# A change to a kernel

A Trainium2 kernel in Tile for eight cores. Each change is traced through the code before it is run; then its result is given, and at the end why.

## The inputs

From the reference program:

~~~python
D_MODEL = 1024
BATCH = 1
SEQ = 256
DEPTH = 2
N_EVEN = (DEPTH + 1) // 2
N_ODD = DEPTH // 2
EPS = 1e-6
GRID_W = 64
MEM_LEN = 256
MEM_HEADS = 4
MEM_HEAD_DIM = 64
MEM_WIDTH = MEM_HEADS * MEM_HEAD_DIM
NA_HEADS = 12
NA_HEAD_DIM = 64
NA_WIDTH = NA_HEADS * NA_HEAD_DIM
NA_WIN_ROWS = 8
NA_WIN_COLS = 16
NA_QBLOCK = 16
NA_BAND = 32
GLA_HEADS = 4
GLA_DK = 96
GLA_DV = 192
GLA_KW = GLA_HEADS * GLA_DK
GLA_VW = GLA_HEADS * GLA_DV
GLA_GATE_RANK = 16
GLA_GATE_NORM = 16.0
GLA_CHUNK = 64
D_FF = 2816
N_EXPERTS = 8
TOP_K = 2
D_FF_EXPERT = 3584
MOE_BLOCK = 256
MIX_WIDTH = NA_WIDTH + MEM_WIDTH
EVEN_IN = 3 * NA_WIDTH + MEM_WIDTH
ODD_IN = 2 * GLA_KW + 2 * GLA_VW + 2 * GLA_GATE_RANK + MEM_WIDTH
kernel_name = "hybrid_natten_gla_moe_encoder"
_drawn_inputs = setup_float32
def setup_float32(seed: int = 0) -> dict:
    key = jax.random.key(0)
    ks = iter(jax.random.split(key, 32))
    D = D_MODEL
    def nrm(shape, scale):
        return scale * jax.random.normal(next(ks), shape, jnp.float32)
    def gain(shape):
        return 1.0 + nrm(shape, 0.02)
    return {
        "x": nrm((BATCH, SEQ, D), 1.0),
        "mem": nrm((BATCH, MEM_LEN, D), 1.0),
        "even_norm1": gain((N_EVEN, D)),
        "even_w_in": nrm((N_EVEN, D, EVEN_IN), D ** -0.5),
        "even_rpb": nrm((N_EVEN, NA_HEADS, 2 * NA_WIN_ROWS - 1, 2 * NA_WIN_COLS - 1), 0.2),
        "even_w_out": nrm((N_EVEN, MIX_WIDTH, D), MIX_WIDTH ** -0.5),
        "even_norm2": gain((N_EVEN, D)),
        "even_w_gate": nrm((N_EVEN, D, D_FF), D ** -0.5),
        "even_w_up": nrm((N_EVEN, D, D_FF), D ** -0.5),
        "even_w_down": nrm((N_EVEN, D_FF, D), D_FF ** -0.5),
        "odd_norm1": gain((N_ODD, D)),
        "odd_w_in": nrm((N_ODD, D, ODD_IN), D ** -0.5),
        "odd_w_gk_fwd": nrm((N_ODD, GLA_GATE_RANK, GLA_KW), GLA_GATE_RANK ** -0.5),
        "odd_b_gk_fwd": nrm((N_ODD, GLA_KW), 0.1),
        "odd_w_gk_bwd": nrm((N_ODD, GLA_GATE_RANK, GLA_KW), GLA_GATE_RANK ** -0.5),
        "odd_b_gk_bwd": nrm((N_ODD, GLA_KW), 0.1),
        "odd_g_norm": gain((N_ODD, GLA_DV)),
        "odd_w_out": nrm((N_ODD, MIX_WIDTH, D), MIX_WIDTH ** -0.5),
        "odd_norm2": gain((N_ODD, D)),
        "odd_w_router": nrm((N_ODD, D, N_EXPERTS), D ** -0.5),
        "odd_w_gate": nrm((N_ODD, N_EXPERTS, D, D_FF_EXPERT), D ** -0.5),
        "odd_w_up": nrm((N_ODD, N_EXPERTS, D, D_FF_EXPERT), D ** -0.5),
        "odd_w_down": nrm((N_ODD, N_EXPERTS, D_FF_EXPERT, D), D_FF_EXPERT ** -0.5),
        "mem_norm": gain((D,)),
        "w_mem_kv": nrm((D, 2 * MEM_WIDTH), D ** -0.5),
        "final_norm": gain((D,)),
    }
def setup_float32(seed=0):
    import zlib
    import numpy as np
    out = dict(_drawn_inputs(seed))
    spreads = {}
    factors = {'even_norm1': 2.964,
     'odd_b_gk_fwd': 17.678,
     'mem_norm': 8.0,
     'final_norm': 21.973,
     'even_norm2': 5.982,
     'odd_w_gk_fwd': 7.024,
     'odd_w_gk_bwd': 8.0,
     'odd_b_gk_bwd': 8.0,
     'odd_g_norm': 59.508,
     'odd_norm2': 8.0,
     'odd_norm1': 2.762}
    for name, (base, spread) in spreads.items():
        noise = np.random.default_rng([zlib.crc32(name.encode()), seed]).standard_normal(out[name].shape)
        drawn = base * np.exp(spread * noise) if base else spread * noise
        out[name] = __import__('jax').numpy.asarray(drawn.astype(out[name].dtype))
    for name, factor in factors.items():
        out[name] = (out[name] * factor).astype(out[name].dtype)
    return out
def setup_inputs():
    return {k: jnp.asarray(v).astype(jnp.bfloat16) for k, v in setup_float32(0).items()}
~~~

## The kernel

This version passes the check below. Parts that the changes do not touch are left out, as marked.

~~~python
from concourse import mybir
import concourse.bass as bass
import numpy as np
A = mybir.AluOpType
F = mybir.ActivationFunctionType
AX = mybir.AxisListType
bf = mybir.dt.bfloat16
f32 = mybir.dt.float32
i32 = mybir.dt.int32
hp = mybir.dt.float16
ALL = ("core_a", "core_b", "hbm")
GROUPS = [list(range(8))]
EPS = 1e-6
# ... lines 14 to 26 left out
def _const_table():
# ... lines 28 to 30 left out
    ident = np.eye(128)
# ... lines 32 to 36 left out
    first, second = (p < 64)[None, :], (p >= 64)[None, :]
    Mf = np.where(second, (row >= 64) & (row <= col), 0.0) - np.where(first, (row > col) & (row < 64), 0.0)
    Mb = np.where(first, (row >= col) & (row < 64), 0.0) - np.where(second, (row >= 64) & (row < col), 0.0)
    tf = np.concatenate([(row > col) * 1.0, Mf, (row <= col) * 1.0], 1) / 16
    tb = np.concatenate([(row >= col) * 1.0, Mb, (row < col) * 1.0], 1) / 16
    anti = ((c64[:, None] == c64[None, :]) & (p[:, None] % 64 + p[None, :] % 64 == 63)) * 1.0
    parts = dict(ident=ident, anti=anti, mask=mask, below=below, fwd=fwd, tf=tf, tb=tb)
# ... lines 44 to 49 left out
def kernel(tc, ins, outs):
    nc = tc.nc
    V, S, T, G, SP = nc.vector, nc.scalar, nc.tensor, nc.gpsimd, nc.sync
    import ml_dtypes
    table, offs = _const_table()
    ctab = nc.inline_tensor(table.astype(ml_dtypes.bfloat16), name="ctab")
    ds = bass.ds
# ... lines 57 to 60 left out
    with es:
        P = es.enter_context(tc.sbuf_pool(name="persist", bufs=1))
        pp = es.enter_context(tc.psum_pool(name="ps", bufs=1))
        def bank(dt=f32):
            n = 512 if dt == f32 else 1024
            return pp.tile([128, n], dt, name="b", tag="b", bufs=8)
        wg = P.tile([128, 8, 3584], bf, name="wg")
        wu = P.tile([128, 8, 3584], bf, name="wu")
        cst = P.tile([128, table.shape[1]], bf, name="cst")
        C = {k: cst[:, a:b] for k, (a, b) in offs.items()}
        ident = C["ident"]
        identh = P.tile([128, 128], hp, name="identh")
        idf = P.tile([128, 128], f32, name="idf")
        onesh = P.tile([128, 1], hp, name="onesh")
        ones16 = P.tile([128, 128], bf, name="ones16")
        ones = P.tile([128, 1], bf, name="ones")
        iota = P.tile([128, 256], bf, name="iota")
        epsc = P.tile([128, 1], f32, name="epsc")
        G.memset(onesh[:], 1.0)
        G.memset(ones[:], 1.0)
        G.memset(epsc[:], EPS)
        G.memset(ones16[:], 1.0 / 16)
        G.iota(iota[:], pattern=[[1, 256]], base=0, channel_multiplier=0, allow_small_or_imprecise_dtypes=True)
        EXP_LN, EXP_TANH = "natural_log_exp_and_others", "exp_and_others"
        def small(n, name, dt=f32):
            return P.tile([128, n], dt, name=name)
        def rsqrt(ss, n, mul, name, keep=False):
            x = small(n, name + "x")
            y = small(n, name + "y")
            V.tensor_scalar(x[:], ss, mul, EPS, op0=A.mult, op1=A.add)
            G.tensor_tensor(y[:], x[:], mhalf[:, 0:n], op=A.pow)
            return x if keep else None, y
        mhalf = small(2, "mhalf")
        G.memset(mhalf[:], -0.5)
        def rsqrt_act(ss, mul, name):
            x, y = small(2, name + "x"), small(2, name + "y")
            S.activation(x[:], ss, F.Ln, bias=epsc[:], scale=mul)
            S.activation(y[:], x[:], F.Exp, scale=-0.5)
            return y
        def exchange(dst, src, pattern, kind="repeat", then=()):
            with tc.collective(replica_groups=GROUPS, shared_outs=[dst], sems=1) as cc:
                (recv,) = cc.sems
                inc = cc.remote_dma_broadcast_einops(dst, src, remote_sem=recv, **{kind: pattern})
                for d in then:
                    tc.keep_in_program_order(G.memset(d, 0.0))
# ... lines 106 to 112 left out
        def gate_of(n):
            return [d[0:1, 0, 0:1] for d, _ in chunks[:n]]
        def load_chunks(n):
            for d, s_ in chunks[:n]:
                SP.dma_start(out=d, in_=s_)
            del chunks[:n]
        Ectx = contextlib.ExitStack()
        E = Ectx.enter_context(tc.sbuf_pool(name="early", bufs=1))
        E1ctx = contextlib.ExitStack()
        E1 = E1ctx.enter_context(tc.sbuf_pool(name="stage1", bufs=1))
        ordered.enter_context(tc.manual_schedule(engines={ET.PE, ET.DVE, ET.Activation, ET.SP}))
        x = ins["x"]
        mem = ins["mem"]
# ... lines 126 to 131 stand in the diff
        pidv = V.partition_id()
# ... lines 133 to 147 stand in the diff
        SP.dma_start(out=wkv[:, :, 64:128], in_=wmv[:, :, ds(jj * 64 + 256, 64)])
        w1 = wu[:, :, 2816:3584]
        win = ins["even_w_in"][0].rearrange("(k p) n -> p k n", p=128)
        SP.dma_start(out=w1[:, :, 0:256], in_=win[:, :, ds(jj * 192, 256)])
        SP.dma_start(out=w1[:, :, 256:512], in_=win[:, :, ds(jj * 192 + 768, 256)])
        bias = E1.tile([128, 3, 4, 64], bf, name="bias")
        rpb = ins["even_rpb"]
        for qr in range(2):
            for a_ in range(4):
                off = (jj * 45 + 7 - hf * 2 - qr + a_) * 31 - 48
                src = bass.AP(rpb, off, [[1, 64], [465, 3], [1, 64]])
                SP.dma_start(out=bias[qr * 64:(qr + 1) * 64, :, a_, :], in_=src)
        SP.dma_start(out=w1[:, :, 512:768], in_=win[:, :, ds(jj * 192 + 1536, 256)])
        SP.dma_start(out=w1[:, :, 192:256], in_=win[:, :, ds(jj * 64 + 2304, 64)])
        SP.dma_start(out=cst[:, 320:], in_=ctab[:, 320:])
        xo = E1.tile([128, 2, 128], bf, name="xo")
        SP.dma_start(out=xo[:], in_=x[0].rearrange("(t p) d -> p t d", p=128)[:, :, ds(pid * 128, 128)])
        wo1 = E.tile([128, 4, 2, 128], bf, name="wo1")
        w_o = ins["even_w_out"][0]
        SP.dma_start(out=wo1[:, :, 0, :], in_=w_o[0:768, :].rearrange("(j r) n -> r j n", j=4)[0:128])
        SP.dma_start(out=wo1[0:64, :, 1, :], in_=w_o[0:768, :].rearrange("(j r) n -> r j n", j=4)[128:192])
        SP.dma_start(out=wo1[64:128, :, 1, :], in_=w_o[768:1024, :].rearrange("(j r) n -> r j n", j=4))
        wgu = E.tile([128, 8, 704], bf, name="wgu")
        SP.dma_start(out=wgu[:, :, 0:352], in_=ins["even_w_gate"][0].rearrange("(k p) n -> p k n", p=128))
        SP.dma_start(out=wgu[:, :, 352:704], in_=ins["even_w_up"][0].rearrange("(k p) n -> p k n", p=128))
        wd = E.tile([128, 3, 1024], bf, name="wd")
        wdv = ins["even_w_down"][0]
        def load_down():
# ... lines 176 to 181 stand in the diff
            SP.dma_start(out=wi[:, :, 96:128], in_=woin[:, :, 2304:2336])
            SP.dma_start(out=wi[:, :, 0:96], in_=woin[:, :, ds(jj * 96 + 384, 96)])
            SP.dma_start(out=wi[:, :, 128:224], in_=woin[:, :, ds(jj * 96, 96)])
            SP.dma_start(out=wi[:, :, 224:288], in_=woin[:, :, ds(jj * 64 + 2336, 64)])
        def load_odd1():
            SP.dma_start(out=wi[:, :, 288:384], in_=woin[:, :, ds(pid * 96 + 1536, 96)])
            SP.dma_start(out=wi[:, :, 384:640], in_=woin[:, :, ds(jj * 192 + 768, 256)])
        wgk = E.tile([128, 192], bf, name="wgk")
        G.memset(wgk[96:128, :], 0.0)
        bgk = E.tile([128, 192], bf, name="bgk")
        gnb = E.tile([128, 96], bf, name="gnb")
        wo2 = E.tile([128, 8, 128], bf, name="wo2")
        w_o2 = ins["odd_w_out"][0]
        wr = P.tile([128, 8], bf, name="wr")
        g4own = P.tile([128, 1], bf, name="g4own")
        gfin = P.tile([128, 128], bf, name="gfin")
        def load_odd2():
            SP.dma_start(out=wgk[96:112, 0:96], in_=ins["odd_w_gk_fwd"][0][:, ds(jj * 96, 96)])
            SP.dma_start(out=wgk[112:128, 96:192], in_=ins["odd_w_gk_bwd"][0][:, ds(jj * 96, 96)])
            SP.dma_start(out=bgk[:, 0:96], in_=ins["odd_b_gk_fwd"][0, ds(jj * 96, 96)].partition_broadcast(128))
            SP.dma_start(out=bgk[:, 96:192], in_=ins["odd_b_gk_bwd"][0, ds(jj * 96, 96)].partition_broadcast(128))
            SP.dma_start(out=gnb[:], in_=ins["odd_g_norm"][0, ds(hf * 96, 96)].partition_broadcast(128))
            SP.dma_start(out=wo2[0:96], in_=w_o2[0:768, :].rearrange("(r p) n -> p r n", p=96))
            SP.dma_start(out=wo2[96:128], in_=w_o2[768:1024, :].rearrange("(r p) n -> p r n", p=32))
            SP.dma_start(out=wr[:], in_=ins["odd_w_router"][0][ds(pid * 128, 128), :])
            SP.dma_start(out=g4own[:], in_=ins["odd_norm2"][0, ds(pid * 128, 128)].unsqueeze(1))
            SP.dma_start(out=gfin[:], in_=ins["final_norm"][ds(pid * 128, 128)].partition_broadcast(128))
        zz = E.tile([128, 512], bf, name="zz")
        G.memset(zz[:], 0.0)
        def warm(n):
            b = bank()
            for _ in range(n):
                T.matmul(b[:], zz[:, 0:128], zz[:], start=True, stop=True)
        warm(6)
        pg = bank(bf)
        gT = P.tile([128, 40], f32, name="gT")
        T.transpose(pg[:, 0:40], graw[:], ident[0:40, 0:40])
        sx, smm = small(2, "sx"), small(2, "smm")
        ux = E1.tile([128, 2, 1024], hp, name="ux")
        um = E1.tile([128, 2, 1024], hp, name="um")
        S.activation(ux[:, 0, :], x_sb[:, 0, :], F.Square, accum_out=sx[:, 0:1])
        V.tensor_copy(identh[:], ident)
        V.scalar_tensor_tensor(ux[:, 1, :], x_sb[:, 1, :], 1.0, x_sb[:, 1, :], op0=A.mult, op1=A.mult, accum_out=sx[:, 1:2])
        rx = rsqrt_act(sx[:], 1.0 / 1024, "rx")
        for t in range(2):
            S.activation(um[:, t, :], mem_sb[:, t, :], F.Square, accum_out=smm[:, t:t + 1])
        rm = rsqrt_act(smm[:], 1.0 / 1024, "rm")
# ... lines 229 to 253 stand in the diff
        kT = E1.tile([128, 2, 256], hp, name="kT")
        v1 = E1.tile([128, 2, 192], hp, name="v1")
# ... lines 256 to 277 stand in the diff
            o = sc[u % 2][:, (u // 2) * 256:(u // 2) * 256 + 256]
            if u < 3:
                T.matmul(o, C["anti"], bias[:, u].rearrange("p a k -> p (a k)"), start=True, stop=False)
                T.matmul(o, qT[lo:lo + 64, ti, :], kT[lo:lo + 64, ti, :], start=False, stop=True)
            else:
                T.matmul(o, qT[64:128, 1, :], kmT[64:128, :], start=True, stop=True)
        LO, TI = (0, 64, 0, 64), (0, 0, 1, 1)
        nmx, sm, rc = small(4, "nmx"), small(4, "sm"), small(4, "rc")
        Pm = E1.tile([128, 4, 256], hp, name="Pm")
        PT = E1.tile([128, 4, 2, 128], hp, name="PT")
        def soft(u):
            s_ = sc[u % 2][:, (u // 2) * 256:(u // 2) * 256 + 256]
            V.tensor_reduce(nmx[:, u:u + 1], s_, axis=AX.X, op=A.max, negate=True)
            S.activation(Pm[:, u, :], s_, F.Exp, bias=nmx[:, u:u + 1], scale=1.0, accum_out=sm[:, u:u + 1])
        def norm_p(u):
            V.reciprocal(rc[:, u:u + 1], sm[:, u:u + 1])
            V.tensor_scalar(Pm[:, u, :], Pm[:, u, :], rc[:, u:u + 1], None, op0=A.mult)
        score(0)
        score(1)
        score(2)
# ... lines 298 to 303 stand in the diff
                T.matmul(pv[:, t * 192:(t + 1) * 192], uT[:, k, t * 128:(t + 1) * 128], w1[:, k, 512:704], start=k == 0, stop=k == 7)
        pkm = bank()
        for k in range(8):
            T.matmul(pkm[64:128, 0:256], wkv[:, k, 0:64], memT[:, k, :], start=k == 0, stop=k == 7)
# ... lines 308 to 311 left out
        for t in range(2):
            for k in range(8):
                T.matmul(pvm[:, t * 64:(t + 1) * 64], memT[:, k, t * 128:(t + 1) * 128], wkv[:, k, 64:128], start=k == 0, stop=k == 7)
        S.activation(v1[:].rearrange("p a b -> p (a b)"), pv[:, 0:384], F.Copy)
        S.copy(vm[:].rearrange("p a b -> p (a b)"), pvm[:, 0:128])
        G.tensor_copy(vmo[:], vm[:, :, ds(G.snap(G.partition_id() % 2) * 32, 32)])
        ptr = [bank(hp), bank(hp)]
        for u in range(4):
# ... lines 320 to 323 left out
            if u % 2:
                (S.copy, V.tensor_copy)[u // 2](PT[:, u - 1:u + 1].rearrange("p u a b -> p (u a b)"), ptr[u // 2][:, 0:512])
# ... lines 326 to 331 left out
        mix1 = E1.tile([128, 256], hp, name="mix1")
        V.tensor_copy(mix1[:], po[:, 0:256])
        ev1 = E.tile([128, 8, 256], hp, name="ev1", tag="ev", bufs=2)
        exchange(ev1[:], mix1[:], "R p f -> S p R f", then=[wi[0:1, 0, 96:97]])
        load_odd0()
        G.tensor_copy(idf[:], ident)
# ... lines 338 to 343 stand in the diff
        for j in range(4):
            for ft in range(2):
                T.matmul(ph[:, 0:256].rearrange("p (t f) -> p t f", t=2), wo1[:, j, ft, :],
                         ev1[:, 2 * j:2 * j + 2, ft * 128:(ft + 1) * 128], start=False, stop=(j == 3 and ft == 1))
        h1 = P.tile([128, 256], f32, name="h1", tag="hA")
        h1b = E.tile([128, 256], hp, name="h1b")
        S.copy(h1b[:], ph[:, 0:256])
        V.tensor_copy(h1[:], ph[:, 0:256])
        ev2 = E.tile([128, 8, 256], hp, name="ev2", tag="ev", bufs=2)
        exchange(ev2[:], h1b[:], "R p f -> S p R f", then=[wd[0:1, 0, 0:1]])
# ... lines 354 to 360 stand in the diff
        S.preload_act_table_set(EXP_TANH)
        def stat_T(ev, name):
            sq = E2.tile([128, 8, 256], hp, name="sqT", tag="big", bufs=2)
            V.tensor_tensor(sq[:, 0:5, :], ev[:, 0:5, :], ev[:, 0:5, :], op=A.mult)
            S.activation(sq[:, 5:8, :], ev[:, 5:8, :], F.Square)
            b = bank()
            for t in range(2):
                for k in range(8):
                    T.matmul(b[:, t:t + 1], sq[:, k, t * 128:(t + 1) * 128], onesh[:], start=k == 0, stop=k == 7)
            return b
        pgt = [bank(), bank()]
# ... lines 372 to 380 stand in the diff
            T.matmul(put[1][:, 0:352], ev2[:, k, 128:256], wguh[:, k, 352:704], start=k == 0, stop=k == 7)
        r2h, r2c = small(2, "r2h"), small(2, "r2c")
        V.tensor_scalar(r2h[:], r2[:], 0.5, None, op0=A.mult)
        V.tensor_tensor(r2c[:], r2h[:], r2[:], op=A.mult)
        hT = E2.tile([128, 3, 256], hp, name="hT")
        for t in range(2):
            th = E2.tile([128, 352], f32, name="th", tag="th", bufs=2)
            hid = E2.tile([128, 352], hp, name="hid", tag="hid", bufs=2)
            S.activation(th[:], pgt[t][:, 0:352], F.Tanh, scale=r2h[:, t:t + 1])
            V.scalar_tensor_tensor(th[:], th[:], 1.0, pgt[t][:, 0:352], op0=A.add, op1=A.mult)
            V.scalar_tensor_tensor(hid[:], put[t][:, 0:352], r2c[:, t:t + 1], th[:], op0=A.mult, op1=A.mult)
            b = bank(hp)
            T.transpose(b[:, 0:128], hid[:, 0:128], identh[:])
            T.transpose(b[:, 128:256], hid[:, 128:256], identh[:])
# ... lines 395 to 400 stand in the diff
            b = bank()
            for f in range(2):
# ... lines 403 to 414 stand in the diff
        for r in range(8):
            T.matmul(pd[:, 0:256], identh[:], rcv1[:, r, :], start=r == 0, stop=r == 7)
        V.tensor_tensor(h2b[:], pd[:, 0:256], h1[:], op=A.add)
        V.tensor_tensor(h2[:], pd[:, 0:256], h1[:], op=A.add)
# ... lines 419 to 454 stand in the diff
        G.tensor_tensor(r3s[:], r3[:], r3[:], op=A.mult)
# ... lines 456 to 491 stand in the diff
            b = E2.tile([96, 256], bf, name="em%d" % d)
            S.activation(a[:], pF[d][0:96, :], F.Exp)
            S.activation(b[:], pF[d][0:96, 128:384], F.Exp, scale=-1.0)
# ... lines 495 to 502 stand in the diff
        for d in range(2):
            a, b = ep[d], em[d]
            m = V.tensor_tensor
            m(a[:, 128:384], a[:, 128:384], qT2[:], op=A.mult)
            m(a[:, 0:128], a[:, 0:128], (kT2, qT2)[d][:, 0:128], op=A.mult)
            m(b[:], b[:], kT2[:], op=A.mult)
            m(a[:, 384:512], a[:, 384:512], (qT2, kT2)[d][:, 128:256], op=A.mult)
# ... lines 510 to 518 left out
                T.matmul(pX[:, 128:256], a[:, 0:128], a[:, 384:512], start=True, stop=True)
            else:
                T.matmul(pX[:, 256:384], a[:, 384:512], a[:, 0:128], start=True, stop=True)
# ... lines 522 to 527 stand in the diff
        pt = bank(hp)
        for t in range(2):
            for kt in range(2):
                T.transpose(pt[:, t * 256 + kt * 128:t * 256 + (kt + 1) * 128], P2[:, t, kt * 128:(kt + 1) * 128], identh[:])
        po2 = bank()
        for t in range(2):
            for s in range(2):
                T.matmul(po2[:, t * 192:(t + 1) * 192], AT[:, s * 256 + t * 128:s * 256 + (t + 1) * 128], v2[:, s, :], start=s == 0, stop=False)
            for h in range(2):
                r = slice(h * 64, h * 64 + 64)
# ... lines 538 to 543 stand in the diff
                T.matmul(pom[:, t * 32:(t + 1) * 32], PT2[:, t, kt * 128:(kt + 1) * 128], vmo[:, kt, :], start=kt == 0, stop=kt == 1)
        so, xo2, ro = small(2, "so"), small(2, "xo2"), small(2, "ro")
        junk = E2.tile([128, 192], bf, name="junk", tag="junk", bufs=2)
        for t in range(2):
            S.activation(junk[:], po2[:, t * 192:(t + 1) * 192], F.Square, accum_out=so[:, t:t + 1])
        V.scalar_tensor_tensor(xo2[:], so[:], 1.0 / 192, ex3[:], op0=A.mult, op1=A.add)
        S.activation(xo2[:], xo2[:], F.Ln)
        S.activation(ro[:], xo2[:], F.Exp, scale=-0.5)
        mix2 = E2.tile([128, 2, 128], bf, name="mix2")
# ... lines 553 to 555 left out
        for t in range(2):
            V.scalar_tensor_tensor(mix2[:, t, 0:96], po2[:, ds(hfv * 96 + t * 192, 96)], ro[:, t:t + 1], gg[:, t, :], op0=A.mult, op1=A.mult)
            T.transpose(pm[:, t * 128:(t + 1) * 128], mix2[:, t, :], ident)
        mixT = E2.tile([128, 256], bf, name="mixT")
        V.tensor_copy(mixT[:], pm[:, 0:256])
        ev5 = E.tile([128, 8, 256], bf, name="ev5", tag="ev", bufs=2)
# ... lines 562 to 567 stand in the diff
        h3T = P.tile([128, 256], f32, name="h3T", tag="hA")
        V.tensor_tensor(h3T[:], pT3[:, 0:256], h2[:], op=A.add)
        ph3 = bank()
        for t in range(2):
            T.transpose(ph3[:, t * 128:(t + 1) * 128], h3T[:, t * 128:(t + 1) * 128], idf[:])
# ... lines 573 to 583 stand in the diff
        for t in range(2):
            T.matmul(plg[:, 16 + t:17 + t], sq3[:, t * 128:(t + 1) * 128], ones[:, 0:1], start=True, stop=True)
        V.tensor_copy(pay[:, 128:PAY], plg[:, 0:18])
        V.tensor_copy(h3[:].rearrange("p a b -> p (a b)"), ph3[:, 0:256])
        junk3 = P.tile([128, 128], bf, name="junk3")
        E2ctx.close()
        Ectx.close()
        Lp = es.enter_context(tc.sbuf_pool(name="late", bufs=1, reuse_waits="tile"))
        ev6 = Lp.tile([128, 8, PAY], f32, name="ev6", tag="ev6")
        exchange(ev6[:], pay[:], "R p f -> S p R f", then=gate_of(len(chunks)))
        load_chunks(len(chunks))
        wdn = [Lp.tile([128, 4, 1024], bf, name="wdn%d" % c) for c in range(7)]
        wds = ins["odd_w_down"][0, 0].rearrange("(m p) n -> p m n", p=128)
        for c in range(7):
# ... lines 598 to 646 stand in the diff
        yT = Lp.tile([128, 8, 96], bf, name="yT")
        y = Lp.tile([96, 1024], bf, name="y")
        GwT = Lp.tile([96, 256], bf, name="GwT")
        def expert_pass(o, n, first):
            for h in range(2):
                b = bank()
# ... lines 653 to 660 stand in the diff
                uv = bu[:, 0:4 * n].rearrange("p (s c) -> p s c", s=4)
                for m in range(4):
# ... lines 663 to 669 left out
                th = Lp.tile([128, 4, 96], f32, name="the", tag="the", bufs=2)
                S.activation(th[:, :, 0:n], gv, F.Tanh, scale=0.5)
                V.scalar_tensor_tensor(th[:, :, 0:n], th[:, :, 0:n], 1.0, gv, op0=A.add, op1=A.mult)
                V.scalar_tensor_tensor(hidE[:, c * 4:(c + 1) * 4, 0:n], uv, 0.5, th[:, :, 0:n], op0=A.mult, op1=A.mult)
            pgw = bank(bf)
            for t in range(2):
                T.transpose(pgw[0:n, t * 128:(t + 1) * 128], Gw[:, t, o:o + n], ident)
            S.copy(GwT[0:n, :], pgw[0:n, 0:256])
            bd = [bank(), bank()]
            for c in range(7):
                for f in range(8):
                    bv = bd[f // 4][:, (f % 4) * n:(f % 4 + 1) * n]
# ... lines 682 to 694 stand in the diff
                    dst = part[:, t, h * 4:(h + 1) * 4, :].rearrange("p a b -> p (a b)")
                    if first:
                        (S.copy if t else V.tensor_copy)(dst, b[:])
                    else:
                        V.tensor_tensor(dst, b[:], dst, op=A.add)
        expert_pass(0, NB, True)
        ordered.close()
        cv = nc.values_load(cnt[0:1, 0:1], min_val=0, max_val=256)
        with tc.If(cv > NB, preferred_fallthrough_block=False):
# ... lines 704 to 709 stand in the diff
        for r in range(8):
            T.matmul(p4[:, 0:256], ident, rcv[:, r].rearrange("p a b -> p (a b)"), start=r == 0, stop=r == 7)
        h4 = Lp.tile([128, 2, 128], f32, name="h4")
        V.tensor_tensor(h4[:].rearrange("p a b -> p (a b)"), p4[:, 0:256], h3[:].rearrange("p a b -> p (a b)"), op=A.add)
        pay2 = Lp.tile([128, 130], f32, name="pay2")
        V.tensor_tensor(pay2[:, 0:128].bitcast(bf).rearrange("p (a b) -> p a b", a=2), h4[:], gfin[:].unsqueeze(1).to_broadcast([128, 2, 128]), op=A.mult)
        pf2 = pay2[:, 128:130]
        for t in range(2):
            S.activation(junk3[:], h4[:, t, :], F.Square, accum_out=pf2[:, t:t + 1])
        ev8 = Lp.tile([128, 8, 130], f32, name="ev8", tag="ev6")
        exchange(ev8[:], pay2[:], "R p f -> S p R f")
# ... lines 721 to 727 stand in the diff
        SP.dma_start(out=out[0, 0:128, :], in_=ob[:, 0].rearrange("p a b -> p (a b)"))
        V.tensor_scalar(ob[:, 1], e8[:, 1], rF[:, 1:2], None, op0=A.mult)
        S.dma_start(out=out[0, 128:256, :], in_=ob[:, 1].rearrange("p a b -> p (a b)"))
~~~

## The check

Each version is built for the chip and then run in the instruction-level simulator with its race detector on. The run must end, and the outputs must be finite and agree with the reference within bounds. A version can fail by a data race, a semaphore race, a deadlock, NaN or inf, wrong values, a read of memory that it has not written, or a refusal by the build. The simulator fills memory that was never written with NaN and refuses most reads of bytes that still belong to an earlier tile. Tile gives a tile its slot at its first write; tiles of one tag take their slots in the order in which the code first writes them, while other ready work may be reordered; a deadlock over slots is found when the kernel is built.

## Change 1, to the kernel above

~~~diff
--- before.py
+++ after.py
@@ -126,6 +126,9 @@
         x_sb = E1.tile([128, 2, 1024], bf, name="x_sb")
         SP.dma_start(out=x_sb[:, 0, :], in_=x[0, 0:128, :])
         SP.dma_start(out=x_sb[:, 1, :], in_=x[0, 128:256, :])
+        SP.dma_start(out=cst[:, 0:320], in_=ctab[:, 0:320])
+        mem_sb = E1.tile([128, 2, 1024], bf, name="mem_sb")
+        SP.dma_start(out=mem_sb[:], in_=mem[0].rearrange("(t p) d -> p t d", p=128))
         pid = SP.partition_id()
         jj = SP.snap(pid // 2)
         hf = SP.snap(pid % 2)
@@ -133,15 +136,12 @@
         hfv = V.snap(pidv % 2)
         pidp = T.partition_id()
         hfp = T.snap(pidp % 2)
-        S.dma_start(out=cst[:, 0:320], in_=ctab[:, 0:320])
-        mem_sb = E1.tile([128, 2, 1024], bf, name="mem_sb")
-        S.dma_start(out=mem_sb[:], in_=mem[0].rearrange("(t p) d -> p t d", p=128))
+        S.preload_act_table_set(EXP_LN)
         graw = E1.tile([40, 128], bf, name="graw")
         S.dma_start(out=graw[0:8, :], in_=ins["even_norm1"][0].rearrange("(k p) -> k p", p=128))
         S.dma_start(out=graw[32:40, :], in_=ins["mem_norm"].rearrange("(k p) -> k p", p=128))
         for i, n in enumerate(["even_norm2", "odd_norm1", "odd_norm2"]):
             S.dma_start(out=graw[8 + i * 8:16 + i * 8, :], in_=ins[n][0].rearrange("(k p) -> k p", p=128))
-        S.preload_act_table_set(EXP_LN)
         wkv = E1.tile([128, 8, 128], bf, name="wkv")
         wmv = ins["w_mem_kv"].rearrange("(k p) n -> p k n", p=128)
         SP.dma_start(out=wkv[:, :, 0:64], in_=wmv[:, :, ds(jj * 64, 64)])
@@ -176,6 +176,7 @@
             for i in range(3):
                 n = 96 if i == 2 else 128
                 SP.dma_start(out=wd[0:n, i, :], in_=wdv[i * 128:i * 128 + n, :])
+        load_chunks(2)
         wi = E.tile([128, 8, 640], bf, name="wi")
         woin = ins["odd_w_in"][0].rearrange("(k p) n -> p k n", p=128)
         def load_odd0():
@@ -229,25 +230,22 @@
         for t in range(2):
             V.tensor_scalar(ux[:, t, :], x_sb[:, t, :], rx[:, t:t + 1], None, op0=A.mult)
         V.tensor_copy(gT[:], pg[:, 0:40])
-        def transposed(u, gcol, name, first):
+        def transposed(u, gcol, name):
             uT = E1.tile([128, 8, 256], hp, name=name)
-            b = None
             for g in range(4):
-                if g % 2 == 0:
-                    b = bank(hp)
+                b = bank(hp)
                 for t in range(2):
                     for k in range(2):
-                        o = (g % 2) * 512 + k * 256 + t * 128
+                        o = k * 256 + t * 128
                         T.transpose(b[:, o:o + 128], u[:, t, (2 * g + k) * 128:(2 * g + k + 1) * 128], identh[:])
-                o = (g % 2) * 512
-                if g % 2 == first:
-                    V.tensor_tensor(uT[:, 2 * g:2 * g + 2, :], b[:, o:o + 512].rearrange("p (k f) -> p k f", k=2),
+                if g % 2 == 0:
+                    V.tensor_tensor(uT[:, 2 * g:2 * g + 2, :], b[:, 0:512].rearrange("p (k f) -> p k f", k=2),
                                     gT[:, gcol + 2 * g:gcol + 2 * g + 2].unsqueeze(2).to_broadcast([128, 2, 256]), op=A.mult)
                 else:
                     for k in range(2):
-                        S.activation(uT[:, 2 * g + k, :], b[:, o + k * 256:o + (k + 1) * 256], F.Copy, scale=gT[:, gcol + 2 * g + k:gcol + 2 * g + k + 1])
+                        S.activation(uT[:, 2 * g + k, :], b[:, k * 256:(k + 1) * 256], F.Copy, scale=gT[:, gcol + 2 * g + k:gcol + 2 * g + k + 1])
             return uT
-        uT = transposed(ux, 0, "uT", 0)
+        uT = transposed(ux, 0, "uT")
         for t in range(2):
             V.tensor_scalar(um[:, t, :], mem_sb[:, t, :], rm[:, t:t + 1], None, op0=A.mult)
         qT = E1.tile([128, 2, 128], hp, name="qT")
@@ -256,22 +254,21 @@
         kmT = P.tile([128, 256], hp, name="kmT")
         vm = P.tile([128, 2, 64], hp, name="vm")
         vmo = P.tile([128, 2, 32], hp, name="vmo")
-        pq, pk = bank(), bank()
+        pq, pk, pq2, pk2 = bank(), bank(), bank(), bank()
         for k in range(8):
             T.matmul(pq[:, 0:128], w1[:, k, 0:128], uT[:, k, ds(hfp * 128, 128)], start=k == 0, stop=k == 7)
         S.activation(qT[:, 0, :], pq[:, 0:128], F.Copy, scale=0.125)
         for k in range(8):
             T.matmul(pk[:, 0:256], w1[:, k, 256:384], uT[:, k, :], start=k == 0, stop=k == 7)
         V.tensor_copy(kT[:, 0, :], pk[:, 0:256])
-        memT = transposed(um, 32, "memT", 1)
         V.tensor_tensor(bias[:].rearrange("p h a k -> p (h a) k"), bias[:].rearrange("p h a k -> p (h a) k"),
                         C["mask"].unsqueeze(1).to_broadcast([128, 12, 64]), op=A.add)
         for k in range(8):
-            T.matmul(pk[0:64, 256:512], w1[:, k, 384:448], uT[:, k, :], start=k == 0, stop=k == 7)
-        for k in range(8):
-            T.matmul(pq[:, 128:256], w1[:, k, 128:256], uT[:, k, ds(hfp * 128, 128)], start=k == 0, stop=k == 7)
-        V.tensor_copy(kT[0:64, 1, :], pk[0:64, 256:512])
-        S.activation(qT[:, 1, :], pq[:, 128:256], F.Copy, scale=0.125)
+            T.matmul(pk2[0:64, 0:256], w1[:, k, 384:448], uT[:, k, :], start=k == 0, stop=k == 7)
+        V.tensor_copy(kT[0:64, 1, :], pk2[0:64, 0:256])
+        for k in range(8):
+            T.matmul(pq2[:, 0:128], w1[:, k, 128:256], uT[:, k, ds(hfp * 128, 128)], start=k == 0, stop=k == 7)
+        S.activation(qT[:, 1, :], pq2[:, 0:128], F.Copy, scale=0.125)
         sc = [bank(), bank()]
         def score(u):
             lo, ti = LO[u], TI[u]
@@ -298,6 +295,7 @@
         soft(0)
         soft(1)
         soft(2)
+        memT = transposed(um, 32, "memT")
         pv = bank()
         for t in range(2):
             for k in range(8):
@@ -338,6 +336,7 @@
         wguh, wih = (w[:].bitcast(hp) for w in (wgu, wi))
         for k in range(8):
             V.tensor_scalar(wguh[:, k, :], wgu[:, k, :], gT[:, 8 + k:9 + k], None, op0=A.mult)
+        warm(6)
         ph = bank()
         for t in range(2):
             T.matmul(ph[:, t * 128:(t + 1) * 128], xo[:, t, :], ident, start=t == 0, stop=False)
@@ -354,7 +353,8 @@
         load_down()
         load_odd1()
         load_odd2()
-        load_chunks(1)
+        load_chunks(2)
+        warm(8)
         E1ctx.close()
         E2ctx = contextlib.ExitStack()
         E2 = E2ctx.enter_context(tc.sbuf_pool(name="stage2", bufs=1, reuse_waits="tile"))
@@ -372,9 +372,10 @@
         put = [bank(), bank()]
         for k in range(8):
             T.matmul(pgt[0][:, 0:352], ev2[:, k, 0:128], wguh[:, k, 0:352], start=k == 0, stop=k == 7)
+        bst2 = stat_T(ev2, "r2")
+        _, r2 = rsqrt(bst2[:, 0:2], 2, 1.0 / 1024, "r2")
         for k in range(8):
             T.matmul(put[0][:, 0:352], ev2[:, k, 0:128], wguh[:, k, 352:704], start=k == 0, stop=k == 7)
-        _, r2 = rsqrt(stat_T(ev2, "r2")[:, 0:2], 2, 1.0 / 1024, "r2")
         for k in range(8):
             T.matmul(pgt[1][:, 0:352], ev2[:, k, 128:256], wguh[:, k, 0:352], start=k == 0, stop=k == 7)
         for k in range(8):
@@ -395,6 +396,8 @@
             T.transpose(b[0:96, 256:384], hid[:, 256:352], identh[:])
             V.tensor_copy(hT[:, 0:2, t * 128:(t + 1) * 128], b[:, 0:256].rearrange("p (a f) -> p a f", a=2))
             S.copy(hT[0:96, 2, t * 128:(t + 1) * 128], b[0:96, 256:384])
+        for k in range(8):
+            V.tensor_scalar(wih[:, k, :], wi[:, k, :], gT[:, 16 + k:17 + k], None, op0=A.mult)
         S.preload_act_table_set(EXP_LN)
         part1 = E2.tile([128, 8, 256], hp, name="part1", tag="big", bufs=2)
         for q in range(4):
@@ -403,12 +406,11 @@
                 for i in range(3):
                     kk = 96 if i == 2 else 128
                     T.matmul(b[:, f * 256:(f + 1) * 256], wd[0:kk, i, (2 * q + f) * 128:(2 * q + f + 1) * 128], hT[0:kk, i, :], start=i == 0, stop=i == 2)
-            (V.tensor_copy, S.copy)[q % 2](part1[:, 2 * q:2 * q + 2, :].rearrange("p a b -> p (a b)"), b[:])
-        for k in range(8):
-            V.tensor_scalar(wih[:, k, :], wi[:, k, :], gT[:, 16 + k:17 + k], None, op0=A.mult)
+            (S.copy, V.tensor_copy)[q % 2](part1[:, 2 * q:2 * q + 2, :].rearrange("p a b -> p (a b)"), b[:])
         rcv1 = E2.tile([128, 8, 256], hp, name="rcv1", tag="big", bufs=2)
         exchange(rcv1[:], part1[:], "R p S f -> S p R f", kind="rearrange", then=gate_of(1))
         load_chunks(1)
+        warm(7)
         h2 = P.tile([128, 256], f32, name="h2")
         h2b = E2.tile([128, 256], hp, name="h2b")
         pd = bank()
@@ -419,36 +421,32 @@
         ev4 = E.tile([128, 8, 256], hp, name="ev4", tag="ev", bufs=2)
         exchange(ev4[:], h2b[:], "R p f -> S p R f", then=gate_of(4))
         load_chunks(4)
+        warm(7)
         pkz = bank()
         for k in range(8):
             T.matmul(pkz[:, 0:256], wih[:, k, 0:128], ev4[:, k, :], start=k == 0, stop=k == 7)
+        zT = E2.tile([128, 256], hp, name="zT")
+        kT2 = E2.tile([96, 256], hp, name="kT2")
+        qT2 = E2.tile([96, 256], hp, name="qT2")
         bst = stat_T(ev4, "r3")
-        pq3 = bank()
-        for k in range(8):
-            T.matmul(pq3[0:96, 0:256], wih[:, k, 128:224], ev4[:, k, :], start=k == 0, stop=k == 7)
-        zT = E2.tile([128, 256], hp, name="zT")
-        S.copy(zT[96:128, :], pkz[96:128, 0:256])
+        V.tensor_copy(zT[96:128, :], pkz[96:128, 0:256])
+        pz2 = bank()
+        for t in range(2):
+            T.matmul(pz2[:, t * 192:(t + 1) * 192], zT[96:128, t * 128:(t + 1) * 128], wgk[96:128, :], start=True, stop=True)
         r3 = rsqrt_act(bst[:, 0:2], 1.0 / 1024, "r3")
         ex3 = small(2, "ex3")
-        kT2 = E2.tile([96, 256], hp, name="kT2")
-        qT2 = E2.tile([96, 256], hp, name="qT2")
         V.tensor_copy(kT2[:], pkz[0:96, 0:256])
-        V.tensor_scalar(ex3[:], bst[:, 0:2], EPS / 1024, EPS * EPS, op0=A.mult, op1=A.add)
-        pz2 = bank()
-        for t in range(2):
-            T.matmul(pz2[:, t * 192:(t + 1) * 192], zT[96:128, t * 128:(t + 1) * 128], wgk[96:128, :], start=True, stop=True)
         pqm = bank()
         for k in range(8):
             T.matmul(pqm[64:128, 0:256], wih[:, k, 224:288], ev4[:, k, :], start=k == 0, stop=k == 7)
-        pB = bank()
-        for t in range(2):
-            for k in range(8):
-                T.matmul(pB[:, t * 96:(t + 1) * 96], ev4[:, k, t * 128:(t + 1) * 128], wih[:, k, 288:384], start=k == 0, stop=k == 7)
+        pq3 = bank()
+        for k in range(8):
+            T.matmul(pq3[0:96, 0:256], wih[:, k, 128:224], ev4[:, k, :], start=k == 0, stop=k == 7)
         z = E2.tile([128, 2, 192], f32, name="z")
+        az = E2.tile([128, 2, 192], f32, name="az")
         for t in range(2):
             V.scalar_tensor_tensor(z[:, t, :], pz2[:, t * 192:(t + 1) * 192], r3[:, t:t + 1], bgk[:], op0=A.mult, op1=A.add)
-        az = E2.tile([128, 2, 192], f32, name="az")
-        S.activation(az[:], z[:], F.Abs)
+            S.activation(az[:, t, :], z[:, t, :], F.Abs)
         S.activation(az[:], az[:], F.Exp, scale=-1.0)
         S.activation(az[:], az[:], F.Ln, bias=1.0)
         r3s, r3q = small(2, "r3s"), small(2, "r3q")
@@ -456,36 +454,36 @@
         G.tensor_scalar(r3q[:], r3[:], 0.125, None, op0=A.mult)
         qmT = E2.tile([128, 256], hp, name="qmT")
         V.tensor_copy(qmT[64:128, :], pqm[64:128, 0:256])
-        tg = E2.tile([128, 2, 96], f32, name="tg")
-        sg = E2.tile([128, 2, 96], f32, name="sg")
-        gg = E2.tile([128, 2, 96], f32, name="gg")
-        for t in range(2):
-            V.tensor_scalar(sg[:, t, :], pB[:, t * 96:(t + 1) * 96], r3[:, t:t + 1], -80.0, op0=A.mult, op1=A.max)
         nm2, sm2, rc2 = small(2, "nm2"), small(2, "sm2"), small(2, "rc2")
         P2 = E2.tile([128, 2, 256], hp, name="P2")
         PT2 = E2.tile([128, 2, 256], hp, name="PT2")
         s2 = bank()
         for t in range(2):
             T.matmul(s2[:, t * 256:(t + 1) * 256], qmT[64:128, t * 128:(t + 1) * 128], kmT[64:128, :], start=True, stop=True)
+        V.tensor_reduce(nm2[:], s2[:].rearrange("p (t k) -> p t k", t=2), axis=AX.X, op=A.max, negate=True)
+        V.tensor_tensor(nm2[:], nm2[:], r3q[:], op=A.mult)
+        lg = E2.tile([128, 2, 192], hp, name="lg")
+        for t in range(2):
+            V.scalar_tensor_tensor(lg[:, t, :], z[:, t, :], 0.0, az[:, t, :], op0=A.min, op1=A.subtract)
+        for t in range(2):
+            S.activation(P2[:, t, :], s2[:, t * 256:(t + 1) * 256], F.Exp, bias=nm2[:, t:t + 1], scale=r3q[:, t:t + 1], accum_out=sm2[:, t:t + 1])
         V.tensor_scalar(qT2[:], pq3[0:96, 0:256], 96.0 ** -0.5, None, op0=A.mult)
-        lg = E2.tile([128, 2, 192], hp, name="lg")
-        for t in range(2):
-            V.scalar_tensor_tensor(lg[:, t, :], z[:, t, :], 0.0, az[:, t, :], op0=A.min, op1=A.subtract)
-        S.activation(tg[:], sg[:], F.Exp, scale=-1.0)
-        S.activation(tg[:], tg[:], F.Ln, bias=1.0)
-        S.activation(tg[:], tg[:], F.Exp, scale=-1.0)
-        G.tensor_tensor(gg[:], tg[:], sg[:], op=A.mult)
-        G.tensor_tensor(gg[:], gg[:], gnb[:].unsqueeze(1).to_broadcast([128, 2, 96]), op=A.mult)
+        V.tensor_scalar(ex3[:], bst[:, 0:2], EPS / 1024, EPS * EPS, op0=A.mult, op1=A.add)
+        pv2 = bank()
+        for t in range(2):
+            for k in range(8):
+                T.matmul(pv2[:, t * 192:(t + 1) * 192], ev4[:, k, t * 128:(t + 1) * 128], wih[:, k, 384:576], start=k == 0, stop=k == 7)
+        tg = E2.tile([128, 2, 96], f32, name="tg")
+        sg = E2.tile([128, 2, 96], f32, name="sg")
+        gg = E2.tile([128, 2, 96], f32, name="gg")
         pF = [bank(), bank()]
         for d, tri in enumerate((C["tf"], C["tb"])):
             for t in range(2):
                 T.matmul(pF[d][0:96, t * 256:(t + 1) * 256], lg[:, t, d * 96:(d + 1) * 96], tri[:, t * 128:t * 128 + 256], start=True, stop=True)
-        pv2 = bank()
+        pB = bank()
         for t in range(2):
             for k in range(8):
-                T.matmul(pv2[:, t * 192:(t + 1) * 192], ev4[:, k, t * 128:(t + 1) * 128], wih[:, k, 384:576], start=k == 0, stop=k == 7)
-        V.tensor_reduce(nm2[:], s2[:].rearrange("p (t k) -> p t k", t=2), axis=AX.X, op=A.max, negate=True)
-        V.tensor_tensor(nm2[:], nm2[:], r3q[:], op=A.mult)
+                T.matmul(pB[:, t * 96:(t + 1) * 96], ev4[:, k, t * 128:(t + 1) * 128], wih[:, k, 288:384], start=k == 0, stop=k == 7)
         ep, em = [], []
         for d in range(2):
             a = E2.tile([96, 512], bf, name="ep%d" % d)
@@ -495,8 +493,6 @@
             ep.append(a)
             em.append(b)
         v2 = E2.tile([128, 2, 192], hp, name="v2")
-        S.activation(P2[:, 0, :], s2[:, 0:256], F.Exp, bias=nm2[:, 0:1], scale=r3q[:, 0:1], accum_out=sm2[:, 0:1])
-        S.activation(P2[:, 1, :], s2[:, 256:512], F.Exp, bias=nm2[:, 1:2], scale=r3q[:, 1:2], accum_out=sm2[:, 1:2])
         for t in range(2):
             S.activation(v2[:, t, :], pv2[:, t * 192:(t + 1) * 192], F.Copy, scale=r3s[:, t:t + 1])
         pX, pY = bank(), bank()
@@ -522,6 +518,11 @@
         AT = E2.tile([128, 768], bf, name="AT")
         YT = E2.tile([128, 2, 64], bf, name="YT")
         S.copy(AT[:, 128:384], pX[:, 128:384])
+        for t in range(2):
+            V.tensor_scalar(sg[:, t, :], pB[:, t * 96:(t + 1) * 96], r3[:, t:t + 1], -80.0, op0=A.mult, op1=A.max)
+        S.activation(tg[:], sg[:], F.Exp, scale=-1.0)
+        S.activation(tg[:], tg[:], F.Ln, bias=1.0)
+        S.activation(tg[:], tg[:], F.Exp, scale=-1.0)
         for a_ in range(2):
             V.tensor_tensor(AT[:, a_ * 384:a_ * 384 + 128], pX[:, a_ * 384:a_ * 384 + 128], C["fwd"], op=A.mult)
         V.tensor_tensor(YT[:], pY[:, 0:128].rearrange("p (a b) -> p a b", a=2), C["below"].unsqueeze(1).to_broadcast([128, 2, 64]), op=A.mult)
@@ -538,6 +539,8 @@
                 T.matmul(po2[r, t * 192:(t + 1) * 192], YT[r, t, :], v2[r, t, :], start=False, stop=True)
         V.tensor_copy(PT2[:].rearrange("p a b -> p (a b)"), pt[:, 0:512])
         V.reciprocal(rc2[:], sm2[:])
+        V.tensor_tensor(gg[:], tg[:], sg[:], op=A.mult)
+        V.tensor_tensor(gg[:], gg[:], gnb[:].unsqueeze(1).to_broadcast([128, 2, 96]), op=A.mult)
         pom = bank()
         for t in range(2):
             for kt in range(2):
@@ -562,6 +565,9 @@
         exchange(ev5[:], mixT[:], "R p f -> S p R f", then=gate_of(1))
         load_chunks(1)
         S.preload_act_table_set(EXP_TANH)
+        wrs = P.tile([128, 8], f32, name="wrs")
+        V.tensor_scalar(wrs[:], wr[:], g4own[:], None, op0=A.mult)
+        warm(7)
         pT3 = bank()
         for c in range(8):
             T.matmul(pT3[:, 0:256], wo2[:, c, :], ev5[:, c, :], start=c == 0, stop=c == 7)
@@ -573,11 +579,9 @@
         h3 = P.tile([128, 2, 128], f32, name="h3")
         PAY = 128 + 18
         pay = P.tile([128, PAY], f32, name="pay")
-        wrs = P.tile([128, 9], f32, name="wrs")
-        G.tensor_scalar(wrs[:, 0:8], wr[:], g4own[:], None, op0=A.mult)
         sq3 = P.tile([128, 256], bf, name="sq3")
         S.activation(sq3[:], h3T[:], F.Square)
-        S.copy(pay[:, 0:128].bitcast(bf), ph3[:, 0:256])
+        S.copy(pay[:, 0:128].bitcast(hp), ph3[:, 0:256])
         plg = bank()
         for t in range(2):
             T.matmul(plg[:, t * 8:(t + 1) * 8], h3T[:, t * 128:(t + 1) * 128], wrs[:, 0:8], start=True, stop=True)
@@ -598,49 +602,50 @@
             SP.dma_start(out=wdn[c][:], in_=wds[:, c * 4:(c + 1) * 4, :])
         fs = small(18, "fs")
         V.tensor_reduce(fs[:], ev6[:, :, 128:PAY].rearrange("p r f -> p f r"), axis=AX.X, op=A.add)
-        _, r4 = rsqrt(fs[:, 16:18], 2, 1.0 / 1024, "r4")
-        u3 = Lp.tile([128, 2, 8, 128], bf, name="u3", tag="u3")
-        hv = ev6[:, :, 0:128].bitcast(bf).rearrange("p r (t f) -> p t r f", t=2)
-        V.tensor_scalar(u3[:, 0], hv[:, 0], r4[:, 0:1], None, op0=A.mult)
-        S.activation(u3[:, 1], hv[:, 1], F.Copy, scale=r4[:, 1:2])
+        hv = ev6[:, :, 0:128].bitcast(hp).rearrange("p r (t f) -> p t r f", t=2)
         m8 = small(16, "m8")
         le = small(2, "le")
         mv = m8[:].rearrange("p (t e) -> p t e", t=2)
         for t in range(2):
             V.max(m8[:, t * 8:(t + 1) * 8], fs[:, t * 8:(t + 1) * 8])
         V.tensor_copy(le[:].unsqueeze(2), fs[:, 0:16].rearrange("p (t e) -> p t e", t=2)[:, :, ds(pidv, 1)])
-        sel = small(2, "sel")
-        V.tensor_tensor(sel[:], le[:], mv[:, :, 1], op=A.is_ge)
         selb = small(2, "selb", bf)
-        V.tensor_copy(selb[:], sel[:])
+        V.tensor_tensor(selb[:], le[:], mv[:, :, 1], op=A.is_ge)
+        SU = C["tb"][:, 256:384]
         pps = bank()
-        SU = C["tb"][:, 256:384]
         T.matmul(pps[:, 0:1], SU, selb[:, 0:1], start=True, stop=True)
         T.matmul(pps[:, 1:2], SU, selb[:, 1:2], start=True, stop=False)
         T.matmul(pps[:, 1:2], ones16[:], selb[:, 0:1], start=False, stop=True)
         T.matmul(pps[:, 2:3], ones16[:], selb[:, 0:1], start=True, stop=False)
         T.matmul(pps[:, 2:3], ones16[:], selb[:, 1:2], start=False, stop=True)
+        _, r4 = rsqrt(fs[:, 16:18], 2, 1.0 / 1024, "r4")
+        sel = small(2, "sel")
+        V.tensor_copy(sel[:], selb[:])
         pos = small(2, "pos")
         V.tensor_scalar(pos[:], pps[:, 0:2], 16.0, None, op0=A.mult)
+        selr = small(2, "selr")
+        V.tensor_tensor(selr[:], sel[:], r4[:], op=A.mult)
+        Gm = Lp.tile([128, 2, 256], hp, name="Gm")
+        for t in range(2):
+            V.tensor_scalar(Gm[:, t, :], iota[:], pos[:, t:t + 1], selr[:, t:t + 1], op0=A.is_equal, op1=A.mult)
         cnt = small(1, "cnt", i32)
-        V.tensor_scalar(cnt[:], pps[:, 2:3], 16.0, None, op0=A.mult)
-        Gm = Lp.tile([128, 2, 256], bf, name="Gm")
-        for t in range(2):
-            V.tensor_scalar(Gm[:, t, :], iota[:], pos[:, t:t + 1], sel[:, t:t + 1], op0=A.is_equal, op1=A.mult)
         ed = small(4, "ed")
-        V.tensor_tensor(ed[:, 0:2], le[:], mv[:, :, 0], op=A.subtract)
-        V.tensor_tensor(ed[:, 2:4], mv[:, :, 1], mv[:, :, 0], op=A.subtract)
-        V.tensor_scalar(ed[:], ed[:], 0.0, None, op0=A.min)
-        V.tensor_tensor(ed[:, 0:2], ed[:, 0:2], r4[:], op=A.mult)
-        V.tensor_tensor(ed[:, 2:4], ed[:, 2:4], r4[:], op=A.mult)
-        S.activation(ed[:], ed[:], F.Exp)
         wt = small(2, "wt")
-        V.tensor_scalar(wt[:], ed[:, 2:4], 1.0, None, op0=A.add)
-        V.reciprocal(wt[:], wt[:])
-        V.tensor_tensor(wt[:], wt[:], ed[:, 0:2], op=A.mult)
         Gw = Lp.tile([128, 2, 256], bf, name="Gw")
-        for t in range(2):
-            V.tensor_scalar(Gw[:, t, :], Gm[:, t, :], wt[:, t:t + 1], None, op0=A.mult)
+        def routing_weight():
+            V.tensor_scalar(cnt[:], pps[:, 2:3], 16.0, None, op0=A.mult)
+            V.tensor_tensor(ed[:, 0:2], le[:], mv[:, :, 0], op=A.subtract)
+            V.tensor_tensor(ed[:, 2:4], mv[:, :, 1], mv[:, :, 0], op=A.subtract)
+            V.tensor_scalar(ed[:], ed[:], 0.0, None, op0=A.min)
+            V.tensor_tensor(ed[:, 0:2], ed[:, 0:2], r4[:], op=A.mult)
+            V.tensor_tensor(ed[:, 2:4], ed[:, 2:4], r4[:], op=A.mult)
+            S.activation(ed[:], ed[:], F.Exp)
+            V.tensor_scalar(wt[:], ed[:, 2:4], 1.0, None, op0=A.add)
+            V.reciprocal(wt[:], wt[:])
+            V.tensor_tensor(wt[:], wt[:], ed[:, 0:2], op=A.mult)
+            V.tensor_tensor(wt[:], wt[:], sel[:], op=A.mult)
+            for t in range(2):
+                V.tensor_scalar(Gw[:, t, :], iota[:], pos[:, t:t + 1], wt[:, t:t + 1], op0=A.is_equal, op1=A.mult)
         part = Lp.tile([128, 2, 8, 128], bf, name="part", tag="ev6")
         XT = Lp.tile([128, 8, 96], bf, name="XT")
         hidE = Lp.tile([128, 28, 96], bf, name="hidE", tag="hidE")
@@ -653,8 +658,10 @@
                 bv = b[:, 0:4 * n].rearrange("p (s c) -> p s c", s=4)
                 for s in range(4):
                     for t in range(2):
-                        T.matmul(bv[:, s, :], u3[:, t, h * 4 + s, :], Gm[:, t, o:o + n], start=t == 0, stop=t == 1)
+                        T.matmul(bv[:, s, :], hv[:, t, h * 4 + s, :], Gm[:, t, o:o + n], start=t == 0, stop=t == 1)
                 V.tensor_tensor(XT[:, h * 4:(h + 1) * 4, 0:n], bv, gT[:, 24 + h * 4:28 + h * 4].unsqueeze(2).to_broadcast([128, 4, n]), op=A.mult)
+            if first:
+                routing_weight()
             for c in range(7):
                 bg, bu = bank(), bank()
                 gv = bg[:, 0:4 * n].rearrange("p (s c) -> p s c", s=4)
@@ -682,13 +689,16 @@
                     for m in range(4):
                         T.matmul(bv, wdn[c][:, m, f * 128:(f + 1) * 128], hidE[:, c * 4 + m, 0:n],
                                  start=c == 0 and m == 0 and f % 4 == 0, stop=c == 6 and m == 3 and f % 4 == 3)
-            py = [bank(bf), bank(bf)]
             for h in range(2):
-                (V.tensor_copy, S.copy)[h](yT[:, h * 4:(h + 1) * 4, 0:n], bd[h][:, 0:4 * n].rearrange("p (s c) -> p s c", s=4))
-                for s in range(4):
-                    T.transpose(py[h][0:n, s * 128:(s + 1) * 128], yT[:, h * 4 + s, 0:n], ident)
-                (V.tensor_copy, S.copy)[h](y[0:n, h * 512:(h + 1) * 512], py[h][0:n, 0:512])
-            for h in range(2):
+                py = bank(bf)
+                for g in range(2):
+                    e = V.tensor_copy if g else S.copy
+                    f0 = h * 4 + g * 2
+                    e(yT[:, f0:f0 + 2, 0:n], bd[h][:, 2 * g * n:2 * (g + 1) * n].rearrange("p (s c) -> p s c", s=2))
+                    for s in range(2):
+                        T.transpose(py[0:n, (2 * g + s) * 128:(2 * g + s + 1) * 128], yT[:, f0 + s, 0:n], ident)
+                V.tensor_copy(y[0:n, h * 512:h * 512 + 256], py[0:n, 0:256])
+                S.copy(y[0:n, h * 512 + 256:h * 512 + 512], py[0:n, 256:512])
                 for t in range(2):
                     b = bank()
                     T.matmul(b[:], GwT[0:n, t * 128:(t + 1) * 128], y[0:n, h * 512:(h + 1) * 512], start=True, stop=True)
@@ -704,6 +714,7 @@
             expert_pass(NB, OVER[0], False)
             with tc.If(cv > NB + OVER[0]):
                 expert_pass(NB + OVER[0], OVER[1], False)
+        S.preload_act_table_set(EXP_LN)
         rcv = Lp.tile([128, 8, 2, 128], bf, name="rcv", tag="hidE")
         exchange(rcv[:], part[:], "R p t S f -> S p R t f", kind="rearrange")
         p4 = bank()
@@ -721,7 +732,7 @@
         fs2 = small(2, "fs2")
         V.tensor_reduce(fs2[:], ev8[:, :, 128:130].rearrange("p r f -> p f r"), axis=AX.X, op=A.add)
         rF = rsqrt_act(fs2[:], 1.0 / 1024, "rF")
-        ob = Lp.tile([128, 2, 8, 128], bf, name="ob", tag="u3")
+        ob = Lp.tile([128, 2, 8, 128], bf, name="ob", tag="ob")
         e8 = ev8[:, :, 0:128].bitcast(bf).rearrange("p r (t f) -> p t r f", t=2)
         out = outs[0]
         V.tensor_scalar(ob[:, 0], e8[:, 0], rF[:, 0:1], None, op0=A.mult)
~~~

### Trace

1. Hunks in order.
 - cst columns 0:320 and `mem_sb` move from the S queue to SP; the table preload moves up.
 - `load_chunks(2)` now stands before `wi`.
 - `transposed` takes one bank per g; `first` goes.
 - `pq2`, `pk2` are new banks; `memT` moves after `soft(2)`.
 - `warm` calls are added; the chunk counts change.
 - `stat_T` for r2 moves between pgt[0] and put[0]; the `wih` scaling moves before part1; the part1 copy engines swap.
 - The ev4 block is reordered: pz2, pq3, pB, sg/tg/gg, P2.
 - `wrs` becomes [128, 8] on V; pay goes through hp instead of bf.
 - Routing: `u3` is deleted, `hv` is an hp view of ev6, Gm is hp and scaled by r4, weights move into `routing_weight()`.
 - `expert_pass` reads `hv`; the py tail is per half.
 - A preload follows the If; `ob` gets tag "ob".

2. First loads. `x_sb`, cst and `mem_sb` are now on one SP queue. DMAs there are unordered in completion, but Tile derives waits from the tiles. The first reader of `ident` is `T.transpose(pg...)`, after the load in program order. Closed by those dependencies.

3. `load_chunks(2)` before `wi`: it pops two pairs and issues plain SP loads with no gate. Could a chunk land on `w1 = wu[:, :, 2816:3584]`, which is still to be read? The chunk list is among the left-out lines 106 to 112, so this stays undecided and carries no weight. Later gates name the head of the remaining list: `gate_of(1)` is followed by `load_chunks(1)`, 4 by 4, 1 by 1, and the rest last. These pairs agree.

4. `transposed`: for each g, o = k*256 + t*128 takes 0, 128, 256, 384. That fills 512 of 1024 hp columns of its own bank, and the reader takes 0:512 or two 256 slices. All columns are written. For g=0 and g=2 V reads; for g=1 and g=3 S reads. No bank has two reading engines.

5. Banks around `memT`. PE first writes go pq, pk, pk2, pq2, sc0, sc1, then four for `memT`. Can PE wait on a slot that only later PE work frees? pq, pk, pk2 and pq2 are freed by S and V copies placed before score. Only sc0 and sc1 stay open for unit 3. That leaves six slots for `memT`, each freed by its own V or S read. No cycle here. `um` is written after uT and before `memT`.

6. `warm` uses `zz` of pool E. The last call follows ev5, and `Ectx.close()` comes after that. The bank has no reader, so PE's own completion frees it.

7. `stat_T` for r2: the "big" order stays sqT, part1, rcv1, sqT. The `wih` scaling reads columns 0:640 of `wi`, covered by the loads 0:96, 96:128, 128:224, 224:288, 288:384 and 384:640. All were issued earlier.

8. ev4 block banks, in PE order: pkz, bst, pz2, pqm, pq3, s2, pv2, pF0, then pF1 as the ninth. The pkz readers (zT and kT2 copies) depend only on pkz, so a slot frees. pB is tenth: pz2 frees through `z`, which needs r3 from S, which needs bst, issued earlier on PE. pX and pY follow the release of pqm by qmT, and of s2, bst and pq3 by V and S operations that wait only on earlier PE work. pB stays open until the sg lines, which stand behind nothing that needs later PE output. No cycle. gg on V reads tg after its third activation.

9. `V.tensor_scalar(wrs[:], wr[:], g4own[:]...)` has a bf16 [P, 1] scalar. The Trainium skill's Vector engine page says such an operand is read at its own dtype. Legal. The matmul reads `wrs[:, 0:8]`, all written.

10. hp payload: `pay[:, 0:128].bitcast(hp)` gives 256 halves, and `hv` reads them back as hp; both ends match. Gm is hp as well, so both matmul operands have two-byte float16. h3 is a residual of moderate size, so fp16 range looks sufficient. `selr = sel * r4` moves the scale into Gm, and Gw multiplies wt by sel directly, so the algebra holds. `routing_weight()` writes cnt and Gw before `T.transpose(pgw..., Gw...)` and before `values_load`.

11. Lifetime of ev6. Before, `u3` had its own tag "u3", and `expert_pass` read u3; ev6 was last read when u3, fs and le were formed. Now `hv = ev6[:, :, 0:128].bitcast(hp)...` is a view of ev6, and the matmul in `expert_pass` is `T.matmul(bv[:, s, :], hv[:, t, h * 4 + s, :], Gm[:, t, o:o + n], ...)`. Who else holds ev6's slot? `part = Lp.tile([128, 2, 8, 128], bf, name="part", tag="ev6")` stands unchanged, and `Lp` has `bufs=1`. ev6 takes 8*146*4 = 4672 bytes, part 2*8*128*2 = 4096. One slot serves both.

12. Does one pass alone close it? In `expert_pass(0, NB, True)` the XT matmuls read hv for h = 0 and 1, and only then, in the tail, does `(S.copy if t else V.tensor_copy)(dst, b[:])` write part for the first time. For that pass alone the order would be right: ev6 read, ev6 freed, part written.

13. The later passes: `with tc.If(cv > NB...)` contains `expert_pass(NB, OVER[0], False)` and, nested, `expert_pass(NB + OVER[0], OVER[1], False)`. Both are traced whatever the runtime count is, and both run the same XT matmuls on hv. So ev6 has accessors after part's first write. The release of ev6 depends on all its accessors, the ones inside the If included.

14. The cycle: V's first `tensor_copy` into part (pass 1, h=0, t=0) must wait for ev6's slot. That slot frees only after PE's hv matmuls in the If. V, S and PE are manually ordered until `ordered.close()`, and the If is a unit after pass 1. In the overflow pass V also executes `V.tensor_tensor(dst, b[:], dst, op=A.add)` on part, which must follow pass 1's write. So part waits for ev6's release, and ev6's release waits for instructions behind part's write. With one slot there is no way out. Could the overflow reads see part's bytes instead? That would need ev6 released before its last accessor, which the release rule excludes.

15. Remaining places. The py tail writes g=0 columns 0:256 and g=1 columns 256:512 before both copies; V and S read one bank under Tile's serialisation. ob under "ob" shares with nothing. ev8 with tag "ev6" comes after part's exchange and is sound in itself.

16. Weighing: the unseen chunk list stays open. The slot conflict of ev6 and part follows from printed lines, holds on every schedule and arises while slots are allocated, before any value is computed. The forecast is a deadlock over the "ev6" slot, found at build.

Verdict before the run: it deadlocks (chance of passing: 4 in 100).

### Result

The version deadlocked.

~~~text
concourse.bass_interp.DeadlockException: Deadlock detected!
Tile rcv_3354 (needed by I-3355, InstRemoteDMABroadcastHostgenTriggerAnt from kernel.py::101) is waiting for a slot of tag 'hidE' of pool 'late' (bufs=1); all of that tag's slots are held by hidE_1009.
Tile part_1007 (needed by I-1777, InstTensorCopy from kernel.py::707) is waiting for a slot of tag 'ev6' of pool 'late' (bufs=1); all of that tag's slots are held by ev6_948.
If the tiles on a line above must be live at the same time, raise bufs= for their tag or give some of them another tag.
Core 0, ins I-1782, InstTensorCopy from kernel.py::697 deadlocked waiting for instruction I-1780, InstTensorCopy from kernel.py::707 to start in instruction I-1782
Core 0, ins I-1783, InstMatmult from kernel.py::699 deadlocked waiting for instruction I-1782, InstTensorCopy from kernel.py::697 to complete in instruction I-1783
Core 0, ins I-1784, InstMatmult from kernel.py::699 deadlocked waiting for instruction I-1782, InstTensorCopy from kernel.py::697 to complete in instruction I-1784
Core 0, ins I-1784, InstMatmult from kernel.py::699 deadlocked waiting for instruction I-1783, InstMatmult from kernel.py::699 to start in instruction I-1784
Core 0, ins I-1785, InstTensorCopy from kernel.py::697 deadlocked waiting for instruction I-1782, InstTensorCopy from kernel.py::697 to complete in instruction I-1785
Core 0, ins I-1785, InstTensorCopy from kernel.py::697 deadlocked waiting for instruction I-1777, InstTensorCopy from kernel.py::707 to start in instruction I-1785
Core 0, ins I-1786, InstMatmult from kernel.py::699 deadlocked waiting for instruction I-1783, InstMatmult from kernel.py::699 to start in instruction I-1786
Core 0, ins I-1787, InstMatmult from kernel.py::699 deadlocked waiting for instruction I-
~~~

## Trying a fix

Steps 11 to 14 found it: I-1777 is the write by which part_1007 waits for the 'ev6' slot held by ev6_948; rcv_3354 waiting on hidE_1009 follows from it. The repair needs another slot for part; tag "ob" holds 4096 bytes, unused until ob, after part's exchange.

~~~diff
--- before.py
+++ after.py
@@ -647,5 +647,5 @@
             for t in range(2):
                 V.tensor_scalar(Gw[:, t, :], iota[:], pos[:, t:t + 1], wt[:, t:t + 1], op0=A.is_equal, op1=A.mult)
-        part = Lp.tile([128, 2, 8, 128], bf, name="part", tag="ev6")
+        part = Lp.tile([128, 2, 8, 128], bf, name="part", tag="ob")
         XT = Lp.tile([128, 8, 96], bf, name="XT")
         hidE = Lp.tile([128, 28, 96], bf, name="hidE", tag="hidE")
~~~

It should pass. part no longer waits for the hv reads; ob waits only for part's exchange, and ev8 for ev6's last read, both earlier. Both tiles under "ob" take 4096 bytes, so the pool does not grow. What remains is a fault the deadlock hid: the chunks loaded before wi could touch w1, and the float16 payload's values are untested. Both look unlikely. Chance of passing: 86 in 100.

The patched version passed the check.

The run confirms that the "ev6" slot was the fault and that the wait on 'hidE' only followed from it; the patched version was not run on a chip. It cures the fault for the check and gives up nothing: `ob` is computed from data that already follows `part`'s exchange. The chunk loads before `wi` and the float16 payload passed only together with the rest, so neither is proven alone.

## Why change 1 failed

A tile's slot is released only after all its accessors, the ones built inside `tc.If` included. The rule comes from Tile's description, and the run bears it out. Before the change, ev6's payload was copied into `u3` ahead of every pass, so no pass read `ev6` and `part` could take its slot.

On a chip. The build stops while the instructions are being ordered, so no program exists and nothing reaches a chip.

The trace in hindsight. The forecast was right, and by the real cause: steps 13 and 14 decided it, and the sizes in step 11 (4672 and 4096 bytes) recount correctly.

Step 11 has two false side remarks. "`u3` had its own tag "u3"": `ob` carried `tag="u3"` too. "ev6 was last read when u3, fs and le were formed": `le` reads `fs`, so ev6's readers were the `fs` reduction and the two instructions that formed `u3`. Neither changes the finding.

Step 5 has a further slip: it keeps `sc0` open for unit 3. By `sc[u % 2]` unit 3 goes to `sc[1]` alone, and `sc[0]` is last read by `soft(2)`, which stands before `memT`. So seven slots come free for `memT`, not six, and the finding of no cycle there stands.

Step 3 rested on left-out lines, and step 8 crossed some before `AT`. The patched version differs only in `part`'s tag, so it settles for the check the doubts over chunk loads, banks and the float16 payload.

To carry over. When a change deletes a copy and reads the source buffer directly, check that buffer's tag: with one slot, every reader, including those in a later conditional pass, must come before the next tile of that tag is first written.
